# Moving the MLA value evacuation from the Scalar engine to the Vector engine, with tidying of the matmul group helper and of the output transposes' signalling

A Trainium2 kernel in raw Bass, reviewed for correctness before it was run.

## The reference

~~~python
import jax, jax.numpy as jnp
from jax import lax
import numpy as np
D_MODEL = 1024
BATCH = 1
SEQ = 256
DEPTH = 2
GRID_W = 64
CTX_LEN = 256
M_HEADS = 4
M_HEAD_DIM = 128
M_WIDTH = M_HEADS * M_HEAD_DIM
M_CHUNK = 128
M_CONV = 5
MLA_HEADS = 8
MLA_Q_RANK = 256
MLA_KV_RANK = 128
MLA_NOPE = 64
MLA_ROPE = 32
MLA_V = 64
MLA_QK = MLA_NOPE + MLA_ROPE
G_HEADS = 8
G_KV_HEADS = 2
G_HEAD_DIM = 64
N_BRANCH = 3
BRANCH_W = 512
D_FF = 2816
Q_BLOCK = 128
ROPE_THETA = 10000.0
EPS = 1e-6
IN_SPLITS = (M_WIDTH, M_WIDTH, M_WIDTH, M_WIDTH, 4 * M_HEADS,
             MLA_Q_RANK, MLA_KV_RANK, MLA_ROPE,
             G_HEADS * G_HEAD_DIM, G_KV_HEADS * G_HEAD_DIM, G_KV_HEADS * G_HEAD_DIM,
             N_BRANCH * D_MODEL)
D_IN = sum(IN_SPLITS)
kernel_name = 'hybrid_mlstm_mla_gqa_prefix_block'
def _rms(x, g):
    xf = x.astype(jnp.float32)
    y = xf * lax.rsqrt(jnp.mean(xf * xf, axis=-1, keepdims=True) + EPS)
    return (y * g.astype(jnp.float32)).astype(x.dtype)
def _modulate(x, g, shift, scale):
    return _rms(x, g) * (1.0 + scale) + shift
def _swiglu(h, w_in, w_out):
    a, b = jnp.split(h @ w_in, 2, axis=-1)
    return (jax.nn.silu(a) * b) @ w_out
def _split_in(z):
    offs = np.cumsum(IN_SPLITS)[:-1].tolist()
    return jnp.split(z, offs, axis=-1)
def _dwconv(x, w):
    pad = w.shape[0] // 2
    return lax.conv_general_dilated(x, w, (1,), [(pad, pad)],
                                    dimension_numbers=('NWC', 'WIO', 'NWC'),
                                    feature_group_count=x.shape[-1])
def _rope_tables(rows, cols, rot_dim):
    quarter = rot_dim // 4
    inv = ROPE_THETA ** (-jnp.arange(quarter, dtype=jnp.float32) / quarter)
    ang = jnp.concatenate([rows[:, None] * inv, cols[:, None] * inv], axis=-1)
    return jnp.cos(ang), jnp.sin(ang)
def _rope(x, cos, sin):
    r = 2 * cos.shape[-1]
    d = x.shape[-1]
    xp, x1, x2 = x[..., :d - r], x[..., d - r:d - r // 2], x[..., d - r // 2:]
    c = cos[None, :, None, :].astype(x.dtype)
    s = sin[None, :, None, :].astype(x.dtype)
    return jnp.concatenate([xp, x1 * c - x2 * s, x2 * c + x1 * s], axis=-1)
def _attend(q, k, v):
    B, T, KH, G, dk = q.shape
    nb = T // Q_BLOCK
    qb = jnp.moveaxis(q.reshape(B, nb, Q_BLOCK, KH, G, dk), 1, 0)
    scale = dk ** -0.5
    def block(qi):
        s = jnp.einsum('bqhgd,bkhd->bhgqk', qi, k).astype(jnp.float32) * scale
        p = jax.nn.softmax(s, axis=-1).astype(v.dtype)
        return jnp.einsum('bhgqk,bkhe->bqhge', p, v)
    o = lax.map(block, qb)
    return jnp.moveaxis(o, 0, 1).reshape(B, T, KH * G * v.shape[-1])
def _mlstm_scan(q, k, v, ig, flog, state):
    B, T, H, dk = q.shape
    nc = T // M_CHUNK
    f32 = jnp.float32
    def chunks(a):
        return jnp.moveaxis(a.astype(f32).reshape((B, nc, M_CHUNK) + a.shape[2:]), 1, 0)
    lower = jnp.tril(jnp.ones((M_CHUNK, M_CHUNK), dtype=bool))[None, :, :, None]
    def step(carry, xs):
        C, n, m = carry
        qc, kc, vc, ic, fc = xs
        b = jnp.cumsum(fc, axis=1)
        dmat = jnp.where(lower, b[:, :, None, :] - b[:, None, :, :] + ic[:, None, :, :], -jnp.inf)
        m_inter = b + m[:, None, :]
        m_t = jnp.maximum(m_inter, jnp.max(dmat, axis=2))
        s = jnp.einsum('bthd,bshd->btsh', qc, kc) * jnp.exp(dmat - m_t[:, :, None, :])
        a = jnp.exp(m_inter - m_t)
        num = jnp.einsum('btsh,bshe->bthe', s, vc) + a[..., None] * jnp.einsum('bthd,bhde->bthe', qc, C)
        den = jnp.sum(s, axis=2) + a * jnp.einsum('bthd,bhd->bth', qc, n)
        h = num / jnp.maximum(jnp.abs(den), jnp.exp(-m_t))[..., None]
        b_end = b[:, -1, :]
        w_log = b_end[:, None, :] - b + ic
        m_new = jnp.maximum(b_end + m, jnp.max(w_log, axis=1))
        decay = jnp.exp(b_end + m - m_new)
        w = jnp.exp(w_log - m_new[:, None, :])
        C = decay[..., None, None] * C + jnp.einsum('bsh,bshd,bshe->bhde', w, kc, vc)
        n = decay[..., None] * n + jnp.einsum('bsh,bshd->bhd', w, kc)
        return (C, n, m_new), h
    state, hs = lax.scan(step, state, (chunks(q), chunks(k), chunks(v), chunks(ig), chunks(flog)))
    h = jnp.moveaxis(hs, 0, 1).reshape(B, T, H, v.shape[-1]).astype(v.dtype)
    return h, state
def _mlstm_prep(q, k, v, gates, w_conv, b_gate):
    B, T, _ = q.shape
    qk = jax.nn.silu(_dwconv(jnp.concatenate([q, k], axis=-1), w_conv))
    q, k = jnp.split(qk, 2, axis=-1)
    q = q.reshape(B, T, M_HEADS, M_HEAD_DIM)
    k = k.reshape(B, T, M_HEADS, M_HEAD_DIM) * (M_HEAD_DIM ** -0.5)
    v = v.reshape(B, T, M_HEADS, M_HEAD_DIM)
    gt = gates.reshape(B, T, 4, M_HEADS).astype(jnp.float32) + b_gate.astype(jnp.float32)
    fwd = (gt[:, :, 0], jax.nn.log_sigmoid(gt[:, :, 1]))
    bwd = (gt[:, :, 2], jax.nn.log_sigmoid(gt[:, :, 3]))
    return q, k, v, fwd, bwd
def _mlstm_out(h, o, g_head):
    B, T = o.shape[:2]
    return _rms(h, g_head.reshape(M_HEADS, M_HEAD_DIM)).reshape(B, T, M_WIDTH) * jax.nn.sigmoid(o)
def _mlstm_branch(pl, pc, w_conv, b_gate, g_head, ctx_out):
    ql, kl, vl, fl, bl = _mlstm_prep(pl[0], pl[1], pl[2], pl[4], w_conv, b_gate)
    qc, kc, vc, fc, bc = _mlstm_prep(pc[0], pc[1], pc[2], pc[4], w_conv, b_gate)
    B = ql.shape[0]
    f32 = jnp.float32
    zero = (jnp.zeros((B, M_HEADS, M_HEAD_DIM, M_HEAD_DIM), f32),
            jnp.zeros((B, M_HEADS, M_HEAD_DIM), f32),
            jnp.zeros((B, M_HEADS), f32))
    def flip(a):
        return jnp.flip(a, axis=1)
    hcf, s_f = _mlstm_scan(qc, kc, vc, fc[0], fc[1], zero)
    hlf, _ = _mlstm_scan(ql, kl, vl, fl[0], fl[1], s_f)
    hcb, s_b = _mlstm_scan(flip(qc), flip(kc), flip(vc), flip(bc[0]), flip(bc[1]), zero)
    hlb, _ = _mlstm_scan(flip(ql), flip(kl), flip(vl), flip(bl[0]), flip(bl[1]), s_b)
    y = _mlstm_out(hlf + flip(hlb), pl[3], g_head)
    yc = _mlstm_out(hcf + flip(hcb), pc[3], g_head) if ctx_out else None
    return y, yc
def _mla_qkv(cq, ckv, kr, g_cq, g_ckv, w_uq, w_ukv, g_q, g_k):
    B, T, _ = cq.shape
    q = (_rms(cq, g_cq) @ w_uq).reshape(B, T, MLA_HEADS, MLA_QK)
    kv = (_rms(ckv, g_ckv) @ w_ukv).reshape(B, T, MLA_HEADS, MLA_NOPE + MLA_V)
    k_rope = jnp.broadcast_to(kr[:, :, None, :], (B, T, MLA_HEADS, MLA_ROPE))
    k = jnp.concatenate([kv[..., :MLA_NOPE], k_rope], axis=-1)
    return _rms(q, g_q), _rms(k, g_k), kv[..., MLA_NOPE:]
def _gqa_qkv(q, k, v, g_q, g_k):
    B, T, _ = q.shape
    q = _rms(q.reshape(B, T, G_HEADS, G_HEAD_DIM), g_q)
    k = _rms(k.reshape(B, T, G_KV_HEADS, G_HEAD_DIM), g_k)
    return q, k, v.reshape(B, T, G_KV_HEADS, G_HEAD_DIM)
def _group(q, n_kv):
    B, T, H, d = q.shape
    return q.reshape(B, T, n_kv, H // n_kv, d)
def _merge(ys, gate_pre, w_branch, w_out):
    B, T, _ = gate_pre.shape
    y = jnp.stack(ys, axis=2)
    proj = jnp.einsum('btnw,nwd->btnd', y, w_branch)
    g = jax.nn.sigmoid(gate_pre.reshape(B, T, N_BRANCH, D_MODEL))
    return jnp.einsum('btnd,btnd->btd', g, proj) @ w_out
def _token_mixer(h, hc, w_in, b_gate, w_conv, g_head, g_cq, g_ckv, w_uq, w_ukv, g_qm, g_km, g_qg, g_kg,
                 w_branch, w_out, rope_mla, rope_gqa, ctx_out):
    pl = _split_in(h @ w_in)
    pc = _split_in(hc @ w_in)
    y_m, yc_m = _mlstm_branch(pl, pc, w_conv, b_gate, g_head, ctx_out)
    qa, ka, va = _mla_qkv(pl[5], pl[6], pl[7], g_cq, g_ckv, w_uq, w_ukv, g_qm, g_km)
    qa_c, ka_c, va_c = _mla_qkv(pc[5], pc[6], pc[7], g_cq, g_ckv, w_uq, w_ukv, g_qm, g_km)
    qa = _rope(qa, *rope_mla)
    ka = _rope(ka, *rope_mla)
    y_a = _attend(qa[:, :, :, None, :], jnp.concatenate([ka, ka_c], axis=1), jnp.concatenate([va, va_c], axis=1))
    qg, kg, vg = _gqa_qkv(pl[8], pl[9], pl[10], g_qg, g_kg)
    qg_c, kg_c, vg_c = _gqa_qkv(pc[8], pc[9], pc[10], g_qg, g_kg)
    qg = _rope(qg, *rope_gqa)
    kg = _rope(kg, *rope_gqa)
    y_g = _attend(_group(qg, G_KV_HEADS), jnp.concatenate([kg, kg_c], axis=1), jnp.concatenate([vg, vg_c], axis=1))
    y = _merge((y_m, y_a, y_g), pl[11], w_branch, w_out)
    if not ctx_out:
        return y, None
    yc_a = _attend(qa_c[:, :, :, None, :], ka_c, va_c)
    yc_g = _attend(_group(qg_c, G_KV_HEADS), kg_c, vg_c)
    yc = _merge((yc_m, yc_a, yc_g), pc[11], w_branch, w_out)
    return y, yc
def setup_inputs(seed: int = 0) -> dict:
    key = jax.random.key(seed)
    ks = jax.random.split(key, 24)
    f32 = jnp.float32
    D = D_MODEL
    def nrm(k, shape, scale):
        return jax.random.normal(k, shape, f32) * scale
    def gain(k, shape):
        return 1.0 + 0.02 * jax.random.normal(k, shape, f32)
    gk = jax.random.split(ks[8], 4)
    b_mgate = jnp.stack([
        nrm(gk[0], (DEPTH, M_HEADS), 0.1),
        jax.random.uniform(gk[1], (DEPTH, M_HEADS), f32, 3.0, 6.0),
        nrm(gk[2], (DEPTH, M_HEADS), 0.1),
        jax.random.uniform(gk[3], (DEPTH, M_HEADS), f32, 3.0, 6.0),
    ], axis=1)
    return {
        'x': nrm(ks[0], (BATCH, SEQ, D), 1.0),
        'c': nrm(ks[1], (BATCH, D), 1.0),
        'ctx': nrm(ks[2], (BATCH, CTX_LEN, D), 1.0),
        'c_ctx': nrm(ks[3], (D,), 1.0),
        'w_mod': nrm(ks[4], (DEPTH, D, 9 * D), 0.5 * D ** -0.5),
        'b_mod': nrm(ks[5], (DEPTH, 9 * D), 0.01),
        'g_norm': gain(ks[6], (DEPTH, 3, D)),
        'w_ffn_in': nrm(ks[7], (DEPTH, 2, D, 2 * D_FF), D ** -0.5),
        'w_ffn_out': nrm(ks[9], (DEPTH, 2, D_FF, D), D_FF ** -0.5),
        'w_in': nrm(ks[10], (DEPTH, D, D_IN), D ** -0.5),
        'b_mgate': b_mgate,
        'w_conv': nrm(ks[11], (DEPTH, M_CONV, 1, 2 * M_WIDTH), M_CONV ** -0.5),
        'g_mhead': gain(ks[12], (DEPTH, M_WIDTH)),
        'g_cq': gain(ks[13], (DEPTH, MLA_Q_RANK)),
        'g_ckv': gain(ks[14], (DEPTH, MLA_KV_RANK)),
        'w_uq': nrm(ks[15], (DEPTH, MLA_Q_RANK, MLA_HEADS * MLA_QK), MLA_Q_RANK ** -0.5),
        'w_ukv': nrm(ks[16], (DEPTH, MLA_KV_RANK, MLA_HEADS * (MLA_NOPE + MLA_V)), MLA_KV_RANK ** -0.5),
        'g_q_mla': gain(ks[17], (DEPTH, MLA_QK)),
        'g_k_mla': gain(ks[18], (DEPTH, MLA_QK)),
        'g_q_gqa': gain(ks[19], (DEPTH, G_HEAD_DIM)),
        'g_k_gqa': gain(ks[20], (DEPTH, G_HEAD_DIM)),
        'w_branch': nrm(ks[21], (DEPTH, N_BRANCH, BRANCH_W, D), BRANCH_W ** -0.5),
        'w_out': nrm(ks[22], (DEPTH, D, D), D ** -0.5),
    }
def reference(x, c, ctx, c_ctx, w_mod, b_mod, g_norm, w_ffn_in, w_ffn_out, w_in, b_mgate, w_conv, g_mhead,
              g_cq, g_ckv, w_uq, w_ukv, g_q_mla, g_k_mla, g_q_gqa, g_k_gqa, w_branch, w_out):
    n_tok = x.shape[1]
    ROWS = n_tok // GRID_W
    rows = jnp.broadcast_to(jnp.arange(ROWS, dtype=jnp.float32)[:, None], (ROWS, GRID_W)).reshape(-1)
    cols = jnp.broadcast_to(jnp.arange(GRID_W, dtype=jnp.float32)[None, :], (ROWS, GRID_W)).reshape(-1)
    rope_mla = _rope_tables(rows, cols, MLA_ROPE)
    rope_gqa = _rope_tables(rows, cols, G_HEAD_DIM)
    s_lat = jax.nn.silu(c)
    s_ctx = jax.nn.silu(c_ctx)
    xc = ctx
    for l in range(DEPTH):
        last = l == DEPTH - 1
        mod = jnp.split((s_lat @ w_mod[l] + b_mod[l])[:, None, :], 9, axis=-1)
        modc = jnp.split((s_ctx @ w_mod[l] + b_mod[l])[None, None, :], 9, axis=-1)
        x = x + 0.5 * mod[2] * _swiglu(_modulate(x, g_norm[l, 0], mod[0], mod[1]), w_ffn_in[l, 0], w_ffn_out[l, 0])
        xc = xc + 0.5 * modc[2] * _swiglu(_modulate(xc, g_norm[l, 0], modc[0], modc[1]), w_ffn_in[l, 0], w_ffn_out[l, 0])
        h = _modulate(x, g_norm[l, 1], mod[3], mod[4])
        hc = _modulate(xc, g_norm[l, 1], modc[3], modc[4])
        y, yc = _token_mixer(h, hc, w_in[l], b_mgate[l], w_conv[l], g_mhead[l], g_cq[l], g_ckv[l], w_uq[l], w_ukv[l],
                             g_q_mla[l], g_k_mla[l], g_q_gqa[l], g_k_gqa[l], w_branch[l], w_out[l],
                             rope_mla, rope_gqa, not last)
        x = x + mod[5] * y
        if not last:
            xc = xc + modc[5] * yc
            xc = xc + 0.5 * modc[8] * _swiglu(_modulate(xc, g_norm[l, 2], modc[6], modc[7]), w_ffn_in[l, 1], w_ffn_out[l, 1])
        x = x + 0.5 * mod[8] * _swiglu(_modulate(x, g_norm[l, 2], mod[6], mod[7]), w_ffn_in[l, 1], w_ffn_out[l, 1])
    return x
_drawn_inputs = setup_inputs
def setup_inputs(seed=0):
    import zlib
    import numpy as np
    out = dict(_drawn_inputs(seed))
    spreads = {}
    factors = {'b_mod': 5.123,
     'g_norm': 8.0,
     'g_mhead': 44.571,
     'g_cq': 8.0,
     'g_ckv': 8.0,
     'g_q_mla': 8.0,
     'g_k_mla': 8.0,
     'g_q_gqa': 8.0,
     'g_k_gqa': 8.0}
    for name, (base, spread) in spreads.items():
        noise = np.random.default_rng([zlib.crc32(name.encode()), seed]).standard_normal(out[name].shape)
        drawn = base * np.exp(spread * noise) if base else spread * noise
        out[name] = __import__('jax').numpy.asarray(drawn.astype(out[name].dtype))
    for name, factor in factors.items():
        out[name] = (out[name] * factor).astype(out[name].dtype)
    return out
~~~

## The kernel before

This version passed the check below.

Parts that the change does not touch are left out, as marked.

~~~python
from contextlib import ExitStack
import concourse.bass as bass
import numpy as np
from concourse import mybir
D, T, DEPTH = 1024, 512, 2
CTX = 256
KT = D // 128
DFF = 2816
FT = DFF // 128
MH, MD, MW = 4, 128, 512
TAPS = 5
NT = T // 128
QR, KVR = 256, 128
AH, NOPE, ROPE, AV = 8, 64, 32, 64
AQK = NOPE + ROPE
GH, GKV, GD = 8, 2, 64
NBR, BW = 3, 512
EPS = 1e-6
THETA = 10000.0
GRID_W = 64
RING = 4
LOADS = 8
UNIT = 512
FILL = 0
AB = 4 * (1 - FILL)
NEG = -1e30
STATS = 2 * AH
CQ_, CK_, CV_, CO_ = 0, 512, 1024, 1536
CGATE = 2048
CCQ = CGATE + 4 * MH
CCKV = CCQ + QR
CKR = CCKV + KVR
CGQ = CKR + ROPE
CGK = CGQ + GH * GD
CGV = CGK + GKV * GD
CBG = CGV + GKV * GD
P_NORM, P_CONV = 0, 3 * KT
P_MH = P_CONV + TAPS * 2 * MH
P_CQ = P_MH + MH
P_CKV = P_CQ + QR // 128
P_QG, P_KG, P_QM, P_KM = P_CKV + 1, P_CKV + 2, P_CKV + 3, P_CKV + 4
P_ROWS = P_KM + 1
M_ROWS = 9 * KT
VECTORS = DEPTH * (5 + 6 + 1 + 4)
def tables():
# ... lines 46 to 52 left out
    def full(dim, head, copies):
# ... lines 54 to 63 left out
        return (np.tile(cos, (copies, 1)), np.tile(sin, (copies, 1)),
# ... lines 65 to 91 left out
MODS = 9 * D // UNIT
EDGE, LOOPS = 3, 2
assert 2 * EDGE + LOOPS * LOADS == FT
FIRST_MODS = 3 * D // UNIT
# ... lines 96 to 111 left out
def make_plan():
    plan, size, ends, place = {}, [], [], []
    def add(key, units, n_groups=1, width=UNIT, where=None):
        plan[key] = (len(size), len(ends))
        for _ in range(n_groups):
# ... lines 117 to 153 left out
MERGE = [(og, name, k) for og in range(2)
# ... lines 155 to 158 left out
def build(nc, t, out, tab_at):
    fp32, f32r = mybir.dt.float32, mybir.dt.float32r
    ALU, ACT, AX = mybir.AluOpType, mybir.ActivationFunctionType, mybir.AxisListType
    plan, size, ends, place = make_plan()
    U = len(size)
    ctx = ExitStack()
    with ctx:
        def sb(name, shape, dt=fp32, where=ctx):
            return where.enter_context(nc.sbuf_tensor(name, shape, dt))
        sems = {}
        def sem(name):
            if name not in sems:
                sems[name] = ctx.enter_context(nc.semaphore(name))
# ... lines 172 to 259 left out
        ps = ctx.enter_context(nc.psum_tensor("ps", [128, 8, 512], fp32))
# ... lines 261 to 267 left out
        banks_free = [sem("banks_free0"), sem("banks_free1")]
        def freed(g):
            return banks_free[place[g][0]], place[g][1] + 1
        def bank(g):
            return 4 * place[g][0]
        def last_groups(g):
# ... lines 274 to 284 left out
        class Chain:
            def __init__(self, eng, name):
                self.eng, self.order, self.counts = eng, sem(name), {}
            def __call__(self, ins, name=None):
# ... lines 289 to 291 left out
                ins.then_inc(s, 1)
                self.eng.wait_ge(s, self.counts[key])
        def scan_tile(d, j):
            return j if d == 0 else (1, 0, 3, 2)[j]
# ... lines 296 to 321 left out
        def _(sp):
# ... lines 323 to 334 left out
            def ffn_loads(l, f):
# ... lines 336 to 344 left out
                for g in range(2):
# ... lines 346 to 366 left out
                    at += EDGE
            def in_units(l, key, col, width, **kw_):
                u0, _ = plan[(l,) + key]
                for k in range(KT):
# ... lines 371 to 417 left out
        def _(pool):
# ... lines 419 to 450 left out
            for l in range(DEPTH):
                pool.wait_ge(*freed(plan[l, "out", 0][1] + 1))
                link(nc.gpsimd.memset(RN[:, :, :], 0.0))
                link(nc.gpsimd.memset(vaug[:, :, :, MD:MD + 1], 1.0), f"mixer_filled_{l}")
# ... lines 455 to 471 left out
                for og in range(2):
                    pool.wait_ge(*freed(plan[l, "branch", og, 1][1]))
                    nc.gpsimd.tensor_tensor(mg[:, og * 4:og * 4 + 4, 0:n_q], mg[:, og * 4:og * 4 + 4, 0:n_q],
                                            sg[:, :, 0:n_q], ALU.add).then_inc(sem("summed_1"), 1)
        @block.scalar
        def _(act):
            A = nc.scalar.activation
            link = Chain(act, "act_order")
            pos = [0]
            def split(u, it=None, per=0):
                off = (lambda v, m: v if it is None else v + it * m)
                act.wait_ge(landed[u % LOADS], off(16 * (u // LOADS + 1), 16 * per // LOADS))
                if u >= RING:
                    act.wait_ge(unit_used, off(u - RING + 1, per))
                n = size[u]
                A(w_hi[:, u % RING, 0:n], w_raw[:, u % LOADS, 0:n], ACT.Copy).then_inc(hi_done, 1)
# ... lines 488 to 492 left out
            def wait_group(g, it=None, per=0):
                act.wait_ge(unit_used, ends[g] if it is None else ends[g] + it * (per * KT))
            def squares(l, j, tiles):
                m_ = 3 * l + j
# ... lines 497 to 499 left out
                for i in tiles:
# ... lines 501 to 504 left out
                    else:
                        act.wait_ge(*freed(g_prev + i // 4))
                    if i >= 3:
                        act.wait_ge(sem("sq_added"), (KT - 1) * m_ + i - 2)
# ... lines 509 to 527 left out
            def ffn(l, f):
# ... lines 529 to 550 left out
                for g in range(2):
# ... lines 552 to 555 left out
                    with act.Fori(0, LOOPS - last) as i:
                        j = 0
                        for what in turn_units(groups):
# ... lines 559 to 562 left out
                            if what != "ffn" and what[1] == KT - 1:
                                act.wait_ge(unit_used, pos[0] - RING + j + i * per)
                                A(mrow[0:4, 0, :], ps[0:4, 4 - bank(g0 + g) + what[0] % 2, :], ACT.Copy).then_inc(sem("mod_rows"), 1)
                    pos[0] += (LOOPS - last) * per
                    if after and g == 1:
# ... lines 568 to 615 left out
            def merge_steps(l, n):
                n_q = T - first_col(l, True)
                for s_, (og, name, k) in enumerate(MERGE):
                    if has_unit(s_ - 1):
                        advance(1)
                    if name == "gates out":
                        g = plan[l, "gate", og, n][1]
                        if k == 0:
                            wait_group(g)
                            if (n, og) in ((0, 1), (1, 0)):
                                act.wait_ge(*freed(plan[l, "branch", 1 - og, 0][1]))
                            elif n and (n, og) != (2, 1):
                                act.wait_ge(sem("summed_1"), 2 * l + 1 + (n == 2))
                            elif n:
                                act.wait_ge(sem("summed_2"), 2 * l + 1)
                        ins = A(sg[:, 2 * k:2 * k + 2, 0:n_q], ps[:, bank(g) + 2 * k:bank(g) + 2 * k + 2, 0:n_q],
                                ACT.Sigmoid)
                        ins.then_inc(sem("half_gates") if k == 0 else banks_free[place[g][0]], 1)
                    if n == NBR - 1 and (og, name, k) == (1, "gate", 3):
                        merged(l, 0, n_q)
# ... lines 636 to 656 left out
            for l in range(DEPTH):
                if l == 0:
                    _, g0 = plan[l, "mod"]
                    def mod_rows(it=None):
                        for b in range(2):
# ... lines 662 to 664 left out
                            A(mrow[0:4, b, :], ps[0:4, bank(g0 + b), :],
                              ACT.Copy).then_inc(banks_free[place[g0 + b][0]], 1)
                    mod_rows()
                    pos[0] += 2 * KT
# ... lines 669 to 681 left out
                for part, name in enumerate(("q", "k")):
# ... lines 683 to 687 left out
                    for i in range(4):
                        if part == 1:
                            act.wait_ge(sem(f"conv_{l}"), i + 1)
                        ins = A(cpad[:, i, s0:2, 2:2 + CTX],
                                ps[:, bank(g) + i, 0:T - c0].rearrange("p (s n) -> p s n", n=CTX), ACT.Copy)
                        ins.then_inc(banks_free[place[g][0]] if i == 3 else sem(f"cpad_{l}"), 1)
                    for i in range(4):
                        n = part * 4 + i
# ... lines 696 to 703 left out
                A(vaug[:, :, :, 0:MD], ps[:, bank(g):bank(g) + 4, :].rearrange("p t (h e) -> p t h e", h=MH),
                  ACT.Copy).then_inc(banks_free[place[g][0]], 1)
                advance(1)
                g = plan[l, "gates"][1]
                wait_group(g)
                A(gz[:, :], ps[0:16, bank(g), :], ACT.Copy).then_inc(banks_free[place[g][0]], 1)
                act.wait_ge(sem(f"rows_{l}"), 2)
                link(A(R[0:36, 4, :], R[0:36, 1, :], ACT.Abs))
# ... lines 712 to 730 left out
                g = plan[l, "cqkv"][1]
                b0 = bank(g)
                wait_group(g)
                link(A(craw[:, 0:2, cq:T], ps[:, b0:b0 + 2, 0:T - cq], ACT.Copy))
                link(A(craw[:, 2, :], ps[:, b0 + 2, :], ACT.Copy))
                A(krs[NOPE:AQK, :], ps[0:ROPE, b0 + 3, :], ACT.Copy).then_inc(banks_free[place[g][0]], 1)
                A(csq[:, 0:2, cq:T], craw[:, 0:2, cq:T], ACT.Square)
                A(csq[:, 2, :], craw[:, 2, :], ACT.Square).then_inc(sem(f"csq_{l}"), 1)
# ... lines 739 to 749 left out
                wait_group(g)
                A(sigo[:, :, cq:T], ps[:, bank(g):bank(g) + 4, 0:T - cq], ACT.Sigmoid).then_inc(banks_free[place[g][0]], 1)
                t0 = cq // 128
                outs = [j for j in range(NT) if scan_tile(0, j) >= t0]
# ... lines 754 to 763 left out
                            ins = A(kw[:, d, tt, :], ps[:, 3, tt * 128:(tt + 1) * 128], ACT.Copy,
                                    scale=tok[:, 8 + tt, 32 * d + h:32 * d + h + 1])
                    ins.then_inc(sem(f"kw_{l}"), 1)
                    for j in range(1, NT):
                        for d in range(2):
                            if j not in outs:
                                continue
                            tt = scan_tile(d, j)
                            n = 2 * (len(outs) * h + outs.index(j)) + d + 1
                            act.wait_ge(sem(f"nmm_{l}"), n)
                            A(an[:, d, :], ps[:, 6 + d, 0:MD + 1], ACT.Copy,
                              scale=tok[:, 4 + tt, 32 * d + h:32 * d + h + 1]).then_inc(sem(f"an_{l}"), 1)
                    if h == MH - 1:
                        A(cn_hi[:, 0:2, cq:T], craw[:, 0:2, cq:T], ACT.Copy)
                        A(cn_hi[:, 2, :], craw[:, 2, :], ACT.Copy).then_inc(sem(f"cn_hi_{l}"), 1)
                    act.wait_ge(sem(f"hsum_{l}"), h + 1)
                    for tt in range(t0, NT):
                        ins = A(sqt[:, tt, :], hsn[:, h, tt, :], ACT.Square, accum_out=rn[:, h, tt:tt + 1])
                    link(ins, f"hsq_{l}")
                A(rn[:, :, t0:], rn[:, :, t0:], ACT.Sqrt, bias=cst[:, 0:1], scale=1.0 / MD).then_inc(sem(f"hrms_{l}"), 1)
                def queries(half):
                    g = plan[l, "uq", half][1]
                    wait_group(g)
                    A(q96[:, half * 4:half * 4 + 4, cq:T], ps[0:AQK, bank(g):bank(g) + 4, 0:T - cq],
                      ACT.Copy).then_inc(banks_free[place[g][0]], 1)
                advance(2)
                queries(0)
                for h in range(MH):
                    act.wait_ge(sem(f"yt_{l}"), h + 1)
                    A(y_hi[0][:, h, cq:T], yt[:, h % 2, cq:T], ACT.Copy).then_inc(sem(f"y0h_{l}"), 1)
                advance(2)
                queries(1)
                advance(1)
                g = plan[l, "kn"][1]
                b0 = bank(g)
                wait_group(g)
                k2 = k96[0:NOPE].rearrange("p (i s) n -> p i s n", s=2)
                link(A(k2[:, :, 0, :], ps[0:NOPE, b0:b0 + 4, :], ACT.Copy))
                A(k2[:, :, 1, :], ps[NOPE:128, b0:b0 + 4, :], ACT.Copy).then_inc(banks_free[place[g][0]], 1)
                advance(1)
                g = plan[l, "kv"][1]
                wait_group(g)
                A(vm[:, :, :], ps[:, bank(g):bank(g) + 4, :], ACT.Copy).then_inc(banks_free[place[g][0]], 1)
                act.wait_ge(*freed(g))
                fill = merge_steps(l, 0)
                qk_norm(l, 0, fill)
                attention(l, 0, fill)
                for _ in fill:
                    pass
                act.wait_ge(sem("ay"), before(l, 0)[1] // 8 + len(items(l)) // 8)
                advance(KT)
                g = plan[l, "gq"][1]
                wait_group(g)
                A(qg[:, :, cq:T], ps[:, bank(g):bank(g) + 4, 0:T - cq], ACT.Copy).then_inc(banks_free[place[g][0]], 1)
                advance(KT)
                g = plan[l, "gkv"][1]
                b0 = bank(g)
                wait_group(g)
                for m in range(GKV):
                    for r in (0, GD):
                        link(A(kg[r:r + GD, m, :], ps[m * GD:(m + 1) * GD, b0, :], ACT.Copy))
                A(vg[:, :, :], ps[:, b0 + 1, :].rearrange("p (t n) -> p t n", n=128), ACT.Copy).then_inc(banks_free[place[g][0]], 1)
                act.wait_ge(*freed(g))
                fill = merge_steps(l, 1)
                qk_norm(l, 1, fill)
                attention(l, 1, fill)
                for _ in fill:
                    pass
                for _ in merge_steps(l, 2):
                    pass
                advance(KT + 4)
                squares(l, 2, range(4))
                advance(KT - 5)
                squares(l, 2, range(4, KT))
                norm(l, 2)
                ffn(l, 1)
            for i in range(2):
                for b in range(2):
                    act.wait_ge(sem("out_t"), i + 1)
                    A(xout[:, i, b * 512:(b + 1) * 512], ps[:, 2 * i + b, :], ACT.Copy).then_inc(sem("out_ready"), 1)
        @block.vector
        def _(dve):
            V = nc.vector
# ... lines 847 to 908 left out
            def residual(l, m, g0, c0, gate, after=None):
                g = g0 + m
                for i in range(4):
                    if after and i < 3:
                        dve.wait_ge(sem("tile_sum"), 3 * (3 * after[0] + after[1] - 1) + i + 1)
                    elif i == 3 or i == 0:
                        dve.wait_ge(unit_used, ends[g])
                    for s, a, b in streams(c0):
                        ins = V.scalar_tensor_tensor(out=x[:, 4 * m + i, a:b], in0=ps[:, bank(g) + i, a - c0:b - c0],
                                                     scalar=mod[:, gate, 4 * m + i, s:s + 1],
                                                     in1=x[:, 4 * m + i, a:b], op0=ALU.mult, op1=ALU.add)
                    ins.then_inc(banks_free[place[g][0]] if i == 3 else sem("x_new"), 1)
                    if after and i:
                        add_squares(*after, [4 * m + i - 1])
                if after:
                    add_squares(*after, [4 * m + 3])
            def ffn(l, f):
# ... lines 926 to 930 left out
                def evac(b, g, it=None):
# ... lines 932 to 936 left out
                    V.tensor_tensor(mt[:, :, 0:n], ps[:, s4_ + 2:s4_ + 4, 0:n], sil[:, :, 0:n],
                                    ALU.mult).then_inc(banks_free[place[g0 + b][0]], 1)
                    dve.wait_ge(sem("mid_hi"), off(done + b + 1))
                    at = bass.ds(2 * g, 2) if it is not None else slice(2 * g, 2 * g + 2)
# ... lines 941 to 1044 left out
            def merge_steps(l, n):
                n_q = T - first_col(l, True)
                def weighted(og, k):
# ... lines 1048 to 1051 left out
                    if k == 0:
                        dve.wait_ge(unit_used, ends[g])
                        dve.wait_ge(*freed(plan[l, "gate", og, n][1]))
                    ins = V.tensor_tensor(sg[:, two, 0:n_q] if n else out4[:, two, :], src, sg[:, two, 0:n_q], ALU.mult)
                    if k == 0:
                        ins.then_inc(sem("half_weighted"), 1)
                    else:
                        ins.then_inc(banks_free[place[g][0]], 1)
                    if n == 2 and k == 1:
                        dve.wait_ge(*freed(g))
                        dve.wait_ge(sem("summed_1"), 2 * l + 2)
                        link(V.tensor_tensor(out4, out4, sg[:, :, 0:n_q], ALU.add), "summed_2")
# ... lines 1064 to 1084 left out
            for l in range(DEPTH):
# ... lines 1086 to 1102 left out
                norm(l, 1)
                dve.wait_ge(*freed(plan[l, "out", 0][1] + 1))
                V.memset(cpad[:, :, :, 0:2], 0.0)
                V.memset(cpad[:, :, :, 2 + CTX:4 + CTX], 0.0).then_inc(sem(f"pads_{l}"), 1)
                for part, name in enumerate(("q", "k")):
# ... lines 1108 to 1111 left out
                    for i in range(4):
# ... lines 1113 to 1115 left out
                        else:
                            dve.wait_ge(*freed(g))
                        if n >= 2:
                            dve.wait_ge(sem(f"qk_{l}"), n - 1)
# ... lines 1120 to 1218 left out
                                         f"cupd_{l}")
                    den = HN[:, :, t0:, MD:MD + 1].rearrange("p d t a -> p d (t a)")
                    dnt = dn[:, :, t0:]
                    floor = tok[:, 12 + t0:16, :].rearrange("p t c -> p c t")[:, h:h + 33:32, :]
                    link(V.scalar_tensor_tensor(out=dnt, in0=den, scalar=-1.0, in1=den, op0=ALU.mult, op1=ALU.max))
                    link(V.tensor_tensor(dnt, dnt, floor, ALU.max))
                    link(V.reciprocal(dnt, dnt))
                    link(V.tensor_tensor(hsn[:, h, t0:, :], HN[:, 0, t0:, 0:MD],
                                         dn[:, 0, t0:].rearrange("p (t a) -> p t a", a=1).to_broadcast([128, nt, MD]),
                                         ALU.mult))
                    for tt in range(t0, NT):
                        ins = V.scalar_tensor_tensor(out=hsn[:, h, tt, :], in0=HN[:, 1, tt, 0:MD],
                                                     scalar=dn[:, 1, tt:tt + 1], in1=hsn[:, h, tt, :],
                                                     op0=ALU.mult, op1=ALU.add)
                    link(ins, f"hsum_{l}")
                dve.wait_ge(sem(f"cn_hi_{l}"), 1)
                V.tensor_tensor(cn_lo[:, 0:2, cq:T], craw[:, 0:2, cq:T], cn_hi[:, 0:2, cq:T].bitcast(fp32), ALU.subtract)
                V.tensor_tensor(cn_lo[:, 2, :], craw[:, 2, :], cn_hi[:, 2, :].bitcast(fp32),
                                ALU.subtract).then_inc(sem(f"cn_lo_{l}"), 1)
                dve.wait_ge(sem(f"hrms_{l}"), 1)
                link(V.reciprocal(rn[:, :, t0:], rn[:, :, t0:]))
                for h in range(MH):
                    V.tensor_tensor(hsn[:, h, t0:, :], hsn[:, h, t0:, :],
                                    rn[:, h, t0:].rearrange("p (t a) -> p t a", a=1).to_broadcast([128, nt, MD]),
                                    ALU.mult).then_inc(sem(f"hout_{l}"), 1)
                dve.wait_ge(*freed(plan[l, "o"][1]))
                for h in range(MH + 1):
                    if h < MH:
                        dve.wait_ge(sem(f"ht_{l}"), h + 1)
                        if h >= 2:
                            dve.wait_ge(sem(f"y0_{l}"), h - 1)
                        V.scalar_tensor_tensor(out=yt[:, h % 2, cq:T], in0=ps[:, y0_bank(l, h), cq:T],
                                               scalar=prm[:, l, P_MH + h:P_MH + h + 1], in1=sigo[:, h, cq:T],
                                               op0=ALU.mult, op1=ALU.mult).then_inc(sem(f"yt_{l}"), 1)
                    if h:
                        dve.wait_ge(sem(f"y0h_{l}"), h)
                        V.tensor_tensor(y_lo[0][:, h - 1, cq:T], yt[:, (h - 1) % 2, cq:T],
                                        y_hi[0][:, h - 1, cq:T].bitcast(fp32), ALU.subtract).then_inc(sem(f"y0_{l}"), 1)
                advance(6)
                fill = merge_steps(l, 0)
                qk_norm(l, 0, fill)
                attention(l, 0, fill)
                for _ in fill:
                    pass
                advance(2 * KT)
                fill = merge_steps(l, 1)
                qk_norm(l, 1, fill)
                attention(l, 1, fill)
                for _ in fill:
                    pass
                for _ in merge_steps(l, 2):
                    pass
                advance(KT)
                residual(l, 0, plan[l, "wout"][1], cq, 5)
                advance(4)
                add_squares(l, 2, range(4))
                advance(KT - 5)
                residual(l, 1, plan[l, "wout"][1], cq, 5, (l, 2))
                norm(l, 2)
                ffn(l, 1)
        @block.tensor
        def _(pe):
            M = nc.tensor.matmul
            TR = nc.tensor.transpose
            def all_free(g):
                for b in last_groups(g):
                    pe.wait_ge(*freed(b))
            def banks(g, it=None, per=0):
                v = place[g][1]
                if v:
                    pe.wait_ge(banks_free[place[g][0]], v if it is None else v + it * per)
                return bank(g)
            def ready(u, it=None, per=0):
                pe.wait_ge(lo_done, u + 1 if it is None else u + 1 + it * per)
                return u % RING
            def passes(dst, pairs, first, final, **kw_):
                for i, (a, b) in enumerate(pairs):
                    ins = M(dst, a, b, start=first and i == 0, stop=final and i == len(pairs) - 1, **kw_)
                return ins
            def three(w, r):
                return ((w[0], r[0]), (w[0], r[1]), (w[1], r[0]))
            def weight(slot, a, b):
                return w_hi[:, slot, a:b], w_lo[:, slot, a:b]
            def tiles4(b0, slot, rhs, n, first, final, count=4, width=128, each=None):
                for m in range(count):
                    if each and m:
                        ins.then_inc(each, 1)
                    ins = passes(ps[0:width, b0 + m, 0:n], three(weight(slot, m * width, (m + 1) * width), rhs),
                                 first, final)
                return ins
            def h_rhs(k, c0):
                return h_hi[:, k, c0:T], h_lo[:, k, c0:T]
            def feature_group(key, g, c0, norm_no=None, count=4):
                u0 = plan[key][0]
                b0 = banks(g)
                for k in range(KT):
                    if norm_no is not None:
                        pe.wait_ge(sem("h"), KT * norm_no + k + 1)
                    ins = tiles4(b0, ready(u0 + k), h_rhs(k, c0), T - c0, k == 0, k == KT - 1, count)
                    if k < KT - 1 or key[1] == "cqkv":
                        ins.then_inc(unit_used, 1)
                return ins
            rows_before, mod_copies = [0], [0]
            def norm_stats(l, j):
                m_ = 3 * l + j
                t0 = first_col(l, j == 2) // 128
                stats, inv = norm_banks(l, j)
                v = place[norm_group(l, j)][1]
                pe.wait_ge(banks_free[place[norm_group(l, j)][0]], v)
                pe.wait_ge(sem("sq_added"), (KT - 1) * (m_ + 1))
                for tt in range(t0, NT):
                    ins = M(ps[:, stats, tt:tt + 1], acc[:, tt * 128:(tt + 1) * 128], tb("ones")[:, 0:1],
                            start=True, stop=True)
                ins.then_inc(sem("ss"), 1)
                all_free(norm_group(l, j))
                pe.wait_ge(sem("rms_inv"), m_ + 1)
                for tt in range(t0, NT):
                    ins = M(ps[:, inv, tt * 128:(tt + 1) * 128], rms[:, tt:tt + 1].to_broadcast([128, 128]), ident,
                            start=True, stop=True)
                ins.then_inc(sem("rms_spread"), 1)
            def ffn(l, f):
                done = FT // 2 * (2 * l + f)
                c0 = first_col(l, f == 1)
                n = T - c0
                u0, g0 = plan[l, "in", f]
                def group(b, first, it=None):
                    b0 = banks(g0 + b, it, 1)
                    for k in range(KT):
                        if first:
                            pe.wait_ge(sem("h"), KT * (3 * l + 2 * f) + k + 1)
                        slot = ready(u0 + b * KT + k, it, 2 * KT)
                        ins = tiles4(b0, slot, h_rhs(k, c0), n, k == 0, k == KT - 1)
                        if k < KT - 1:
                            ins.then_inc(unit_used, 1)
                    finish(ins, g0 + b)
                group(0, True)
                with pe.Fori(0, FT // 4) as i:
                    for b in (1, 2):
                        group(b, False, i)
                u0, g0 = plan[l, "out", f]
                for g in range(2):
# ... lines 1360 to 1363 left out
                    def unit(u, k, it=None, per=0):
                        slot = ready(u, it, per)
                        kk = k if it is None else bass.ds(it * LOADS + k, 1)
                        final = it is None and k == FT - 1
                        return tiles4(b0, slot, (mid_hi[:, kk, 0:n], mid_lo[:, kk, 0:n]), n, k == 0, final,
                                      each=sem("tile_sum") if final and g and (l, f) != (DEPTH - 1, 1) else None)
                    if g and beside(l, f, 0)[0]:
                        pe.wait_ge(sem("mod_copied"), mod_copies[0])
                    for k in range(EDGE):
                        unit(u0 + k, k).then_inc(unit_used, 1)
                    u0 += EDGE
                    per = LOADS + groups * KT
                    free = 4 - b0
                    with pe.Fori(0, LOOPS) as i:
                        j = f_ = turned = 0
                        for what in turn_units(groups):
                            if what == "ffn":
                                unit(u0 + j, EDGE + f_, i, per).then_inc(unit_used, 1)
                                f_ += 1
                            elif what == "turn":
# ... lines 1384 to 1392 left out
                            else:
                                m, k = what
                                if (m, k) == (0, 0):
                                    pe.wait_ge(*freed(g0 + g - 1))
                                slot = ready(u0 + j, i, per)
                                M(ps[0:4, free + m % 2, :], s4[:, k, :], w_hi[:, slot, :], start=k == 0, stop=False)
                                M(ps[0:4, free + m % 2, :], s4[:, k, :], w_lo[:, slot, :], start=False,
                                  stop=k == KT - 1).then_inc(unit_used, 1)
                            j += 1
                    u0 += LOOPS * per
# ... lines 1403 to 1405 left out
                    for k in range(EDGE):
                        ins = unit(u0 + k, FT - EDGE + k)
                        if k < EDGE - 1:
                            ins.then_inc(unit_used, 1)
                    u0 += EDGE
                    finish(ins, g0 + g)
# ... lines 1412 to 1506 left out
            def merge_steps(l, n):
                cq = first_col(l, True)
                for s_, (og, name, k) in enumerate(MERGE):
                    if has_unit(s_):
# ... lines 1511 to 1513 left out
                        tiles4(b0, ready(u0 + k), (rhs[0][:, k, cq:T], rhs[1][:, k, cq:T]), T - cq,
                               k == 0, not has_unit(s_ + 1)).then_inc(unit_used, 1)
                    yield
            def finish(ins, g):
                ins.then_inc(unit_used, 1)
            pe.wait_ge(sem("tab_in"), 16)
            pe.wait_ge(sem("s_act"), 1)
# ... lines 1521 to 1539 left out
            for l in range(DEPTH):
# ... lines 1541 to 1549 left out
                def mod_pair(u, g, j, it=None):
                    for b in range(2):
                        b0 = banks(g + b, it, 1)
                        for k in range(KT):
                            slot = ready(u + b * KT + k, it, 2 * KT)
                            M(ps[0:4, b0, :], s4[:, k, :], w_hi[:, slot, :], start=k == 0, stop=False)
                            M(ps[0:4, b0, :], s4[:, k, :], w_lo[:, slot, :], start=False,
                              stop=k == KT - 1).then_inc(unit_used, 1)
                    for b in range(2):
                        fs, fv = freed(g + b)
# ... lines 1560 to 1576 left out
                for k in range(KT):
# ... lines 1578 to 1582 left out
                    if k < KT - 1:
                        ins.then_inc(unit_used, 1)
                finish(ins, g)
                u0, g = plan[l, "gates"]
# ... lines 1587 to 1591 left out
                finish(ins, g)
                pe.wait_ge(*freed(plan[l, "gates"][1]))
                sel = tb("sel").rearrange("p (a n) -> p a n", n=36)
                back = gz[:, :].rearrange("p (s n) -> p s n", s=2)[:, :, ::-1]
# ... lines 1596 to 1601 left out
                for k in range(KT):
                    slot = ready(u0 + k)
                    for m in range(3):
                        c0 = cq if m < 2 else 0
                        ins = passes(ps[:, b0 + m, 0:T - c0], three(weight(slot, m * 128, (m + 1) * 128), h_rhs(k, c0)),
                                     k == 0, k == KT - 1)
                    ins.then_inc(unit_used, 1)
                slot = ready(u0 + KT)
                for k in range(KT):
# ... lines 1611 to 1627 left out
                for k in range(KT):
                    tiles4(b0, ready(u0 + k), h_rhs(k, cq), n_q, k == 0, k == KT - 1).then_inc(unit_used, 1)
                    if k == 3:
                        pe.wait_ge(sem(f"csq_{l}"), 1)
# ... lines 1632 to 1649 left out
                pe.wait_ge(sem(f"cn_{l}"), 1)
                pe.wait_ge(*freed(plan[l, "o"][1]))
                pe.wait_ge(sem(f"qk_{l}"), 2 * MH)
                for h in range(MH):
# ... lines 1654 to 1689 left out
                def queries(half):
                    u0, g = plan[l, "uq", half]
                    b0 = banks(g)
                    for k in range(2):
                        ins = tiles4(b0, ready(u0 + k), (cn_hi[:, k, cq:T], cn_lo[:, k, cq:T]), n_q, k == 0, k == 1,
                                     4, AQK)
                        if k == 0:
                            ins.then_inc(unit_used, 1)
                    finish(ins, g)
                pe.wait_ge(sem(f"cn_lo_{l}"), 1)
# ... lines 1700 to 1708 left out
                b0 = banks(g)
                finish(tiles4(b0, ready(u0), (cn_hi[:, 2, :], cn_lo[:, 2, :]), T, True, True), g)
                u0, g = plan[l, "kv"]
                b0 = banks(g)
                slot = ready(u0)
                for tt in range(NT):
                    c = slice(tt * 128, (tt + 1) * 128)
                    ins = passes(ps[:, b0 + tt, :], three((cn_hi[:, 2, c], cn_lo[:, 2, c]), weight(slot, 0, 512)),
                                 True, True)
                finish(ins, g)
                qk_norm_attend(l, 0, plan[l, "kv"][1] + 1, merge_steps(l, 0))
                g = plan[l, "gq"][1]
                finish(feature_group((l, "gq"), g, cq), g)
                u0, g = plan[l, "gkv"]
                b0 = banks(g)
                for k in range(KT):
                    slot = ready(u0 + k)
                    passes(ps[:, b0, :], three(weight(slot, 0, 128), h_rhs(k, 0)), k == 0, k == KT - 1)
                    for tt in range(NT):
                        c = slice(tt * 128, (tt + 1) * 128)
                        ins = passes(ps[:, b0 + 1, c], three((h_hi[:, k, c], h_lo[:, k, c]), weight(slot, 128, 256)),
                                     k == 0 and tt == 0, k == KT - 1, skip_group_check=True)
                    if k < KT - 1:
                        ins.then_inc(unit_used, 1)
                finish(ins, g)
                qk_norm_attend(l, 1, g + 1, merge_steps(l, 1))
                for _ in merge_steps(l, 2):
                    pass
                u0, g0 = plan[l, "wout"]
                for og in range(2):
                    b0 = banks(g0 + og)
                    for k in range(KT):
                        if og == 0:
                            pe.wait_ge(sem("g"), 2 * l + k // 4 + 1)
                        ins = tiles4(b0, ready(u0 + og * KT + k), (g_hi[:, k, 0:n_q], g_lo[:, k, 0:n_q]), n_q,
                                     k == 0, k == KT - 1, each=sem("tile_sum") if og and k == KT - 1 else None)
                        if k < KT - 1:
                            ins.then_inc(unit_used, 1)
                    finish(ins, g0 + og)
                norm_stats(l, 2)
                ffn(l, 1)
            all_free(plan["end"][1])
            for i in range(2):
                for k in range(KT):
                    ins = TR(ps[:, 2 * i + k // 4, k % 4 * 128:(k % 4 + 1) * 128],
                             x[:, k, CTX + i * 128:CTX + (i + 1) * 128], ident)
                ins.then_inc(sem("out_t"), 1)
_INS = ["x", "c", "ctx", "c_ctx", "w_mod", "b_mod", "g_norm", "w_ffn_in", "w_ffn_out", "w_in", "b_mgate", "w_conv",
        "g_mhead", "g_cq", "g_ckv", "w_uq", "w_ukv", "g_q_mla", "g_k_mla", "g_q_gqa", "g_k_gqa", "w_branch", "w_out"]
def kernel(**inputs):
    import concourse.bacc as bacc
    from concourse.bass_utils import run_bass_kernel_spmd
    nc = bacc.Bacc("TRN2", target_bir_lowering=False, num_devices=1)
    arrays, t = {}, {}
    table, tab_at = tables()
    for name, a in [(n, np.ascontiguousarray(inputs[n])) for n in _INS] + [("tab", table)]:
        arrays[f"in_{name}"] = a
        t[name] = nc.dram_tensor(f"in_{name}", a.shape, mybir.dt.from_np(a.dtype), kind="ExternalInput").ap()
    out = nc.dram_tensor("out", (1, T - CTX, D), mybir.dt.float32, kind="ExternalOutput").ap()
    build(nc, t, out, tab_at)
    r = run_bass_kernel_spmd(nc, [arrays], core_ids=[0])
    return r.results[0]["out"]
~~~

## The change

The change takes the copy of the MLA value projection out of PSUM off the Scalar engine's path and gives it to the Vector engine, so that the Scalar engine can start the query/key norm without first making that copy. The bank handover keeps its semaphore: the Vector engine waits for the `kv` group's last unit, copies four banks into `vm` and raises `banks_free`. `feature_group` loses a `count` argument and a `cqkv` case that its callers no longer need. The closing transposes signal `out_t` as each one finishes, so that the Scalar engine can begin draining the result early.

~~~diff
--- before.py
+++ after.py
@@ -799,13 +799,10 @@
                 wait_group(g)
                 k2 = k96[0:NOPE].rearrange("p (i s) n -> p i s n", s=2)
                 link(A(k2[:, :, 0, :], ps[0:NOPE, b0:b0 + 4, :], ACT.Copy))
                 A(k2[:, :, 1, :], ps[NOPE:128, b0:b0 + 4, :], ACT.Copy).then_inc(banks_free[place[g][0]], 1)
+                act.wait_ge(*freed(g))
                 advance(1)
-                g = plan[l, "kv"][1]
-                wait_group(g)
-                A(vm[:, :, :], ps[:, bank(g):bank(g) + 4, :], ACT.Copy).then_inc(banks_free[place[g][0]], 1)
-                act.wait_ge(*freed(g))
                 fill = merge_steps(l, 0)
                 qk_norm(l, 0, fill)
                 attention(l, 0, fill)
                 for _ in fill:
@@ -1254,8 +1251,11 @@
                         dve.wait_ge(sem(f"y0h_{l}"), h)
                         V.tensor_tensor(y_lo[0][:, h - 1, cq:T], yt[:, (h - 1) % 2, cq:T],
                                         y_hi[0][:, h - 1, cq:T].bitcast(fp32), ALU.subtract).then_inc(sem(f"y0_{l}"), 1)
                 advance(6)
+                g = plan[l, "kv"][1]
+                dve.wait_ge(unit_used, ends[g])
+                V.tensor_copy(vm[:, :, :], ps[:, bank(g):bank(g) + 4, :]).then_inc(banks_free[place[g][0]], 1)
                 fill = merge_steps(l, 0)
                 qk_norm(l, 0, fill)
                 attention(l, 0, fill)
                 for _ in fill:
@@ -1307,16 +1307,16 @@
                                  first, final)
                 return ins
             def h_rhs(k, c0):
                 return h_hi[:, k, c0:T], h_lo[:, k, c0:T]
-            def feature_group(key, g, c0, norm_no=None, count=4):
+            def feature_group(key, g, c0, norm_no=None):
                 u0 = plan[key][0]
                 b0 = banks(g)
                 for k in range(KT):
                     if norm_no is not None:
                         pe.wait_ge(sem("h"), KT * norm_no + k + 1)
-                    ins = tiles4(b0, ready(u0 + k), h_rhs(k, c0), T - c0, k == 0, k == KT - 1, count)
-                    if k < KT - 1 or key[1] == "cqkv":
+                    ins = tiles4(b0, ready(u0 + k), h_rhs(k, c0), T - c0, k == 0, k == KT - 1)
+                    if k < KT - 1:
                         ins.then_inc(unit_used, 1)
                 return ins
             rows_before, mod_copies = [0], [0]
             def norm_stats(l, j):
@@ -1751,9 +1751,9 @@
             for i in range(2):
                 for k in range(KT):
                     ins = TR(ps[:, 2 * i + k // 4, k % 4 * 128:(k % 4 + 1) * 128],
                              x[:, k, CTX + i * 128:CTX + (i + 1) * 128], ident)
-                ins.then_inc(sem("out_t"), 1)
+                    ins.then_inc(sem("out_t"), 1)
 _INS = ["x", "c", "ctx", "c_ctx", "w_mod", "b_mod", "g_norm", "w_ffn_in", "w_ffn_out", "w_in", "b_mgate", "w_conv",
         "g_mhead", "g_cq", "g_ckv", "w_uq", "w_ukv", "g_q_mla", "g_k_mla", "g_q_gqa", "g_k_gqa", "w_branch", "w_out"]
 def kernel(**inputs):
     import concourse.bacc as bacc
~~~

## The check

The check is the build for the chip, then a run in the instruction-level simulator with its race detector on. The run must end, and the outputs must be finite and agree with the reference within bounds. The ways it can end:

A. it passes
B. a data race: two accesses to the same memory (SBUF, PSUM or DRAM) that nothing orders, a PSUM bank conflict among them
C. a semaphore race: a wait that different increments can meet, or an increment or clear that is not ordered with a wait and can change what the wait sees
D. deadlock or hang: instructions wait on each other for ever, whether the build finds the cycle, the simulator stops, or the run times out
E. NaN or inf turns up in an output or on the way
F. wrong values: finite, but they differ from the reference by more than the check allows
G. a read of memory that was never written or still holds another tile's data, or an access out of bounds
H. the build refuses the kernel: no space, an operand or instruction that the hardware rules do not allow, or a check of the builder such as low-precision accumulation
I. the chip stops the program with an error

## The review, before the run

**1. Output transposes, `out_t` (least trust).** PE writes `ps[:, 2 * i + k // 4, k % 4 * 128:...]` for i in 0..1 and k in 0..7. That is eight transposes per i, filling banks 0 and 1, then banks 2 and 3. ACT is the reader: `act.wait_ge(sem("out_t"), i + 1)`, then `A(xout[:, i, ...], ps[:, 2 * i + b, :], ACT.Copy)`.

Before the change, `ins.then_inc(sem("out_t"), 1)` stood outside the k loop. There were two increments in all, so value 1 meant banks 0 and 1 were complete and value 2 meant banks 2 and 3 were complete.

The increment is now inside the k loop, giving 16 increments, while the ACT waits are untouched at 1, 1, 2, 2.
- i = 0, b = 0: the wait passes after transpose k = 0, when only columns 0..127 of bank 0 are written. ACT reads all 512 columns while PE still has k = 1, 2, 3 to write there.
- i = 0, b = 1: the wait is still 1. Bank 1 is written by the fourth to seventh further transposes, and nothing orders the read after them.
- i = 1: a wait of 2 is met by the second transpose of i = 0. Nothing orders the reads of banks 2 and 3 after the transposes that fill them.

Correct waits would be `8 * (i + 1)`, or `8 * i + 4 * (b + 1)` per bank. No other wait covers this. `all_free(plan["end"][1])` orders PE behind earlier users of the banks, not ACT behind PE. PE and ACT also meet in one bank and quadrant, which the Trainium skill's "PSUM — Partial Sum Buffer" page calls a collision. If nothing detected the race, the result would be old PSUM contents in `xout`. The detector should report the unordered accesses first. These banks were all written earlier, so an unwritten read is not the likely report. Only PE raises `out_t`, in order, so this is not a semaphore race.

**2. The `kv` evacuation on DVE.** The writer of the banks is PE, ending with `finish(ins, g)`, which raises `unit_used`. DVE waits `unit_used >= ends[g]`, so the read is ordered. The next user of that half needs the `banks_free` increment, which is still raised exactly once.

The previous increment on that half comes from ACT. It is ordered before DVE's through PE's `banks(g)` wait and then `unit_used`. Safe.

**3. Deadlock around `kv`.** DVE's `advance(6)` covers kn (1), kv (1) and the first four units of the merge gate that follows, so `w_lo` for kv exists before DVE blocks. ACT makes the kv unit's high half in the `advance(2)` before `queries(0)`. PE's kv matmuls need only those and a bank that ACT freed in `queries(1)`. No cycle appears.

**4. `vm` and `k96`.** `vm` is read by PE's attention, which follows the kv group. The handover semaphore is unchanged, so for that read the engine that writes it does not matter. Layer 1's write follows layer 1's kv matmuls, which follow layer 0's attention on PE. For `k96`, `act.wait_ge(*freed(g))` with g = kn still makes ACT wait for its own copy before `qk_norm`.

ACT no longer makes the kv copy before `qk_norm`, but the `unit_used` wait in its `advance(1)` still holds it until PE has finished kv.

**5. Shapes and hardware rules.** `V.tensor_copy(vm[:, :, :], ps[:, bank(g):bank(g) + 4, :])` uses the same patterns as the old ACT copy. VectorE may read PSUM and write SBUF. Safe.

**6. `feature_group`.** The visible call passes no `count`. The shown `cqkv` code has its own loop with its own `then_inc(unit_used, 1)`, so the removed branch looks dead. A hidden caller that passes `count` would break the build, which is unlikely.

**7. Numerics.** The value copy keeps its contents. The accumulation order is unchanged.

Chances: A 2%, B 90%, C 2%, D 1%, E 0.5%, F 2.5%, G 1%, H 0.8%, I 0.2%.

Forecast: B.

## The result

The version failed with a data race.

~~~text
PsumBankConflict: PSUM bank conflict (core 0): Activation READ(ps) and the earlier PE WRITE(ps) both use PSUM bank 0, partitions 0-31, and nothing orders them: the earlier instruction is PE instruction #12075 and engine Activation is only synchronized with PE instructions through #12072. Two engines may not access one 2048-byte PSUM bank within the same 32-partition quadrant at the same time, reads included and whether or not their bytes overlap (here partitions 0-127 on PE and 0-127 on Activation): the bank is one single-ported RAM per partition and the hardware does not arbitrate. On trn2 the NEFF runs to completion and NRT reports TRAINIUM_NC_ERROR_TYPE_PSUM_COLLISION (NRT_EXEC_COMPLETED_WITH_ERR, code 1004), a colliding read can return corrupted data and a colliding Activation or DVE write is mostly dropped; measured for every pairing of a PE write, an Activation read or write and a DVE read or write in one block, clean across quadrants and across banks. Order the two with a semaphore wait, or put them on different banks. (neuron-cc's scheduler fences such pairs, in a pass concourse does not run; Tile serializes the accesses to each PSUM bank.)
Prior Instruction I-23372 :  PE Matmult out=[dt.float32@ps_set+384:[[4096, 128], [1, 128]]] in=[dt.float32@tab_set:[[2735, 128], [1, 128]], dt.float32@x_set+1792:[[4096, 128], [1, 128]]] start_tensor_calc=True stop_tensor_calc=True is_transpose=True tile_size=(128, 128) tile_position=(0, 0)  update:S[out_t]++1
Current Instruction I-7428 : ACT Activation wait:S[out_t]>=1 out=[dt.float32@xout_set:[[2048, 128], [1, 512]]] in=[dt.float32@ps_set:[[4096, 128], [1, 512]], 0, 1, 0] func=ActivationFunctionType.Copy  update:S[out_ready]++1
~~~

## The repair

A later version passed the same check. Against the failing version:

~~~diff
--- before.py
+++ after.py
@@ -1746,19 +1746,19 @@
                             ins.then_inc(unit_used, 1)
                     finish(ins, g0 + og)
                 norm_stats(l, 2)
                 ffn(l, 1)
             all_free(plan["end"][1])
             for i in range(2):
                 for k in range(KT):
                     ins = TR(ps[:, 2 * i + k // 4, k % 4 * 128:(k % 4 + 1) * 128],
                              x[:, k, CTX + i * 128:CTX + (i + 1) * 128], ident)
-                    ins.then_inc(sem("out_t"), 1)
+                ins.then_inc(sem("out_t"), 1)
 _INS = ["x", "c", "ctx", "c_ctx", "w_mod", "b_mod", "g_norm", "w_ffn_in", "w_ffn_out", "w_in", "b_mgate", "w_conv",
         "g_mhead", "g_cq", "g_ckv", "w_uq", "w_ukv", "g_q_mla", "g_k_mla", "g_q_gqa", "g_k_gqa", "w_branch", "w_out"]
 def kernel(**inputs):
     import concourse.bacc as bacc
     from concourse.bass_utils import run_bass_kernel_spmd
     nc = bacc.Bacc("TRN2", target_bir_lowering=False, num_devices=1)
     arrays, t = {}, {}
     table, tab_at = tables()
     for name, a in [(n, np.ascontiguousarray(inputs[n])) for n in _INS] + [("tab", table)]:
~~~

## Why

**The fault.** The closing loop in the tensor block transposes `x` into banks 0 to 3, eight transposes per `i`. The change moved one line inward by a level:

`ins.then_inc(sem("out_t"), 1)`

It now runs in every trip of `for k in range(KT)`. `out_t` therefore rises 16 times instead of 2. The consumer on the Scalar engine did not change:

`act.wait_ge(sem("out_t"), i + 1)`

Before the change, value 1 meant that all eight transposes of `i = 0` were done, so banks 0 and 1 were complete. Value 2 meant the same for banks 2 and 3. After it, value 1 means one transpose is done and value 2 means two are.

**How the message comes about.**
- The Activation instruction reads `ps_set` from offset 0, 512 columns, into `xout_set` from offset 0, with `wait:S[out_t]>=1`. In the code that is `i = 0, b = 0`.
- The PE instruction writes `ps_set+384` and reads `x_set+1792`. Element `x[:, k, CTX + i * 128]` sits at `512 * k + 256 + 128 * i`. For `i = 0, k = 3` that is 1536 + 256 = 1792, and `k % 4 * 128` is 384. So it is the fourth transpose of `i = 0`.
- The tool says Activation is synchronized only through PE #12072, while the write is #12075. Three instructions back from `k = 3` is `k = 0`, the transpose whose increment meets the wait for 1.

The transposes `k = 1, 2, 3` therefore write bank 0 with nothing ordering the Activation read after them. The detector calls this a bank conflict, because both engines use bank 0 in the same partitions. Here the bytes overlap as well, since the read covers all 512 columns.

By the same counting, the other three reads are unordered too. With `i = 0, b = 1` the wait is still 1 while `k = 4..7` fill bank 1. With `i = 1` the wait for 2 is met by the second transpose of `i = 0`, before banks 2 and 3 are written. The printed message names one pair, so those three are read from the code, not shown by a run.

**The repair.** Its one changed line moves the increment back out of the `k` loop, so that `ins` is the transpose `k = 7`. The Trainium skill, page "TensorE: Matmul & The Clock Gate", states that matmuls complete in program order, and a PE transpose is a matmul. An increment on the eighth therefore covers the seven before it. Two increments again match waits for 1 and 2. This cures the ordering; it does not merely silence the detector.

Leaving 16 increments and raising the waits to `8 * (i + 1)`, or to `8 * i + 4 * (b + 1)` per bank, would also fit the arithmetic (not run).

**What has nothing to do with it.** The repair leaves everything else in the change as it was: the `kv` copy on the Vector engine with its `dve.wait_ge(unit_used, ends[g])`, the moved `act.wait_ge(*freed(g))`, and the shortened `feature_group`. The repaired version passes with all of these, so none of them caused a failure of this check.

**Not settled.** No run shows what values `xout` would have received.

## On a chip

It can do harm on a chip: a PE write and a ScalarE read of one bank and quadrant can meet, and the Trainium skill's page "PSUM — Partial Sum Buffer" says such a run ends with status 1004 and colliding reads mostly return wrong data. Even without a collision the copy could take columns that the transposes had not yet written, as the wait counts in the code show.

## The review in hindsight

The review was right, in letter and in place. The step that decided it was counting both sides of `out_t`: "16 increments, while the ACT waits are untouched at 1, 1, 2, 2", followed by asking which transposes value 1 proves complete. Its answer for `i = 0, b = 0`, that `k = 1, 2, 3` are still open, contains the very pair the tool reported. It also gave waits that fit the new count.

Two points were weaker. It said an undetected race would leave "old PSUM contents in `xout`". That describes a read which comes too early; a read that truly collides can return corrupted data, as the tool message says.

The paragraphs on `kv` lean on the left-out plan and `advance` for which half the group occupies and which unit each step covers. "a bank that ACT freed in `queries(1)`" is inferred from code order. The passing repair, which keeps the `kv` move, bears out the conclusion.

## What to carry to other kernels

When an increment moves across a loop boundary, recount it against every wait on that semaphore: moved inward, the same wait value stands for less finished work; moved outward, it stands for more, or may never be reached. For each wait, name the last producer instruction that the value proves complete, and compare it with everything the consumer reads. In PSUM make that comparison by bank and quadrant, because two engines conflict there even when their bytes do not overlap.
